# A change to a kernel

A Trainium2 kernel in raw Bass for eight cores. Each change is traced through the code before it is run; then its result is given, and at the end why.

## The inputs

From the reference program:

~~~python
D_MODEL = 2048
BATCH = 4
SEQ = 2048
DEPTH = 1
SSM_WIDTH = D_MODEL // 2
SSM_GROUP = 16
SSM_GROUPS = SSM_WIDTH // SSM_GROUP
SSM_STATE = 64
DT_MIN = 0.001
DT_MAX = 0.1
POOL_WIDTH = D_MODEL // 2
POOL_WINDOWS = (2, 4, 8, 16)
POOL_GROUP = POOL_WIDTH // len(POOL_WINDOWS)
N_BRANCH = 2
IN_WIDTH = SSM_WIDTH + POOL_WIDTH + N_BRANCH * D_MODEL
D_FF = 4 * D_MODEL
N_MOD = 6
LN_EPS = 1e-5
ALPHA = (2.0 * DEPTH) ** 0.25
BETA = (8.0 * DEPTH) ** -0.25
def setup_inputs(seed: int = 0) -> dict:
    key = jax.random.key(seed)
    ks = jax.random.split(key, 26)
    f32 = jnp.float32
    L = DEPTH
    def nrm(k, shape, scale):
        return jax.random.normal(k, shape, f32) * scale
    n_idx = jnp.arange(SSM_STATE, dtype=f32)
    return {
        'x': nrm(ks[0], (BATCH, SEQ, D_MODEL), 1.0),
        'c': nrm(ks[1], (BATCH, D_MODEL), 1.0),
        'w_ada': nrm(ks[2], (L, D_MODEL, N_MOD * D_MODEL), 0.5 * D_MODEL ** -0.5),
        'b_ada': nrm(ks[3], (L, N_MOD * D_MODEL), 0.02),
        'w_in': nrm(ks[4], (L, D_MODEL, IN_WIDTH), D_MODEL ** -0.5),
        'lam_re': -0.5 + nrm(ks[5], (L, SSM_GROUPS, SSM_STATE), 0.01),
        'lam_im': math.pi * n_idx + nrm(ks[6], (L, SSM_GROUPS, SSM_STATE), 0.01),
        'log_dt': jax.random.uniform(ks[7], (L, SSM_GROUPS), f32,
                                     math.log(DT_MIN), math.log(DT_MAX)),
        'ssm_b_re': nrm(ks[8], (L, SSM_GROUPS, SSM_STATE, SSM_GROUP), (2.0 * SSM_GROUP) ** -0.5),
        'ssm_b_im': nrm(ks[9], (L, SSM_GROUPS, SSM_STATE, SSM_GROUP), (2.0 * SSM_GROUP) ** -0.5),
        'ssm_c_re': nrm(ks[10], (L, SSM_GROUPS, SSM_GROUP, SSM_STATE), (2.0 * SSM_STATE) ** -0.5),
        'ssm_c_im': nrm(ks[11], (L, SSM_GROUPS, SSM_GROUP, SSM_STATE), (2.0 * SSM_STATE) ** -0.5),
        'ssm_d': nrm(ks[12], (L, SSM_WIDTH), 1.0),
        'w_glu_val': nrm(ks[13], (L, SSM_WIDTH, D_MODEL), BETA * SSM_WIDTH ** -0.5),
        'w_glu_gate': nrm(ks[14], (L, SSM_WIDTH, D_MODEL), SSM_WIDTH ** -0.5),
        'w_pool': nrm(ks[15], (L, len(POOL_WINDOWS), POOL_GROUP, POOL_GROUP), POOL_GROUP ** -0.5),
        'pool_scale': 1.0 + nrm(ks[16], (L, POOL_WIDTH), 0.1),
        'w_pool_out': nrm(ks[17], (L, POOL_WIDTH, D_MODEL), BETA * POOL_WIDTH ** -0.5),
        'w_out': nrm(ks[18], (L, D_MODEL, D_MODEL), BETA * D_MODEL ** -0.5),
        'ln1_g': 1.0 + nrm(ks[19], (L, D_MODEL), 0.02),
        'ln1_b': nrm(ks[20], (L, D_MODEL), 0.02),
        'w_ff1': nrm(ks[21], (L, D_MODEL, D_FF), D_MODEL ** -0.5),
        'w_ff2': nrm(ks[22], (L, D_FF, D_MODEL), BETA * D_FF ** -0.5),
        'ln2_g': 1.0 + nrm(ks[23], (L, D_MODEL), 0.02),
        'ln2_b': nrm(ks[24], (L, D_MODEL), 0.02),
    }
~~~

## The kernel

This version passes the check below. Parts that the changes do not touch are left out, as marked.

~~~python
import numpy as np
from contextlib import ExitStack
import concourse.bass as bass
import concourse.mybir as mybir
from concourse.bass_utils import run_bass_kernel_spmd
F32 = mybir.dt.float32
BF16 = mybir.dt.bfloat16
I32 = mybir.dt.int32
ALU = mybir.AluOpType
AF = mybir.ActivationFunctionType
AX = mybir.AxisListType
D = 2048
T = 1024
DFF = 8192
KB = 1024
ALPHA = float(2.0 ** 0.25)
EPS = 1e-5
TWO_PI = float(2.0 * np.pi)
SIN_SCALE = TWO_PI * 0.9999995
# ... lines 20 to 30 stand in the diff
        return [(f, half) for f in range(8) for half in range(2)] + rest
    if qd:
        return [(f, half) for f in range(16) for half in range(2)]
    head = [(f, 0) for f in range(8)] + [(f, 1) for f in range(8)]
    return head + [(f, half) for f in range(8, 16) for half in range(2)]
def last_ff2_order():
    return [(nb, j) for j in (0, 1) for nb in range(3)] + [(3, 0), (3, 1)] + [(nb, j) for j in range(2, 8) for nb in range(4)]
def ff2_order(qd):
    return last_ff2_order() if qd == 3 else [(nb, j) for nb in range(4) for j in range(8)]
class Psum:
    def __init__(self):
        self.at = {}
        self.uses = [0] * 8
        self.turn = 0
        self.skip = None
    def claim(self, *key):
        b = self.turn
        if b == self.skip:
            b = (b + 1) % 8
        self.turn = (b + 1) % 8
        self.at[key] = (b, self.uses[b])
        self.uses[b] += 1
def psum_plan():
# ... lines 54 to 82 left out
        if j:
            for n2 in range(2):
                p.claim("uo", j - 1, n2)
    for b in range(8):
        p.claim("ugo", b)
        p.claim("so", b, 0)
        p.claim("so", b, 1)
        for g2 in range(2):
            p.claim("xc", b, g2)
            p.claim("tu", b, g2)
        for name in s5_ada(b):
            p.claim(*name)
        p.claim("z", b)
    for k8 in range(8):
# ... lines 97 to 117 stand in the diff
    for nb in range(4):
        for j in range(4, 8):
            p.claim("wo", nb, j)
            if j == 6:
                for q in range(4):
                    p.claim("tr2", nb, q)
    for qd in range(4):
        for n, (f, half) in enumerate(ff1_order(qd)):
            p.claim("f1", qd, f, half)
            if qd == 0 and n in (0, 2, 4, 6):
                for q in range(4):
                    p.claim("tr2", 4 + n // 2, q)
        for nb, j in ff2_order(qd):
            p.claim("f2", qd, nb, j)
    return p.at
def weight_plan():
    order = [(("ada", i), i % 2) for i in range(8)] + [(("wu", 0), 0), (("wu", 1), 1)]
    order += [(name, n % 2) for n, name in enumerate(S5_ADA + [("wq", 0), ("wq", 1)])]
# ... lines 136 to 142 stand in the diff
    ring = [(kind, qd, k) for qd in (1, 2, 3) for kind in ("f1", "f2") for k in range(4)]
    ring.remove(("f2", 3, 1))
    order += [(name, (2, 0, 1)[n % 3]) for n, name in enumerate(ring)]
    order.insert(-2, (("f2", 3, 1), 4))
    got, reach, holder = {}, [0] * 5, [None] * 5
    holder[3] = ("gb", 3)
    holder[4] = ("f1 first half",)
    for name, b in order:
        reach[b] += 32 if name[0] == "glu" else 16
        got[name] = (b, reach[b], holder[b])
        holder[b] = name
    return got
def last_group(name):
    kind = name[0]
    if kind == "ada":
        return ("ada",)
    if kind in ("adac", "g1", "g2"):
# ... lines 160 to 164 left out
    if kind == "wpool":
        return ("pw", 7, 1)
    if kind == "glu":
        return ("gate", name[1], 7)
    if kind in ("ga", "po", "gb"):
# ... lines 170 to 177 left out
def wsrc(w, r0, nrows, c0, ncols):
    return w[r0:r0 + nrows, c0:c0 + ncols].rearrange("(kc p) n -> p kc n", p=128)
def build():
    nc = bass.Bass("TRN2", target_bir_lowering=False)
    def din(name, shape, dt=F32):
        return nc.dram_tensor(name, list(shape), dt, kind="ExternalInput").ap()
    x_own = din("x_own", [T, D])
    x_prev = din("x_prev", [T, D])
    c_row = din("c_row", [D])
    flag_d = din("flag", [128, 1])
    w_ada = din("w_ada", [D, 6 * D])
    b_ada = din("b_ada", [1, 6 * D])
    w_in = din("w_in", [D, 6144])
# ... lines 191 to 198 left out
    w_val = din("w_glu_val", [1024, D])
    w_gate = din("w_glu_gate", [1024, D])
    w_pool = din("w_pool", [1024, 256])
    pool_scale = din("pool_scale", [1024])
    w_pool_out = din("w_pool_out", [1024, D])
    w_out = din("w_out", [D, D])
    ln1_g = din("ln1_g", [1, D])
    ln1_b = din("ln1_b", [1, D])
    w_ff1 = din("w_ff1", [D, DFF])
    w_ff2 = din("w_ff2", [DFF, D])
    ln2_g = din("ln2_g", [1, D])
    ln2_b = din("ln2_b", [1, D])
# ... lines 211 to 215 left out
    out_d = nc.dram_tensor("out", [T, D], F32, kind="ExternalOutput").ap()
# ... lines 217 to 219 left out
    with es:
        def sb(shape, dtype, name):
            return es.enter_context(nc.sbuf_tensor("s_" + name, list(shape), dtype))
# ... lines 223 to 236 left out
        pscale = sb([128, 8], F32, "pscale")
# ... lines 238 to 250 left out
        bank_free = [sem("bank_free%d" % i) for i in range(8)]
# ... lines 252 to 286 left out
        pooled_rdy = sem("pooled_rdy")
# ... lines 288 to 302 left out
        BIG, RB = 64 * KB, 152 * KB
        def carve(base, off, n, dt):
            return at_kb(base + off, n, dt)
        def fb(b):
            return bank[b][:]
# ... lines 308 to 351 left out
        class ScanTiles:
            def __init__(self, region, base):
# ... lines 354 to 361 left out
                self.zt = carve(region, base + 20608, 2048, BF16).rearrange("p (j q g2 h) -> p j q g2 h", j=8, q=4, g2=2)
# ... lines 363 to 372 left out
        qsT = carve(BIG, 16 * KB, 16 * KB, BF16).rearrange("p (k n) -> p k n", k=8)
# ... lines 374 to 377 left out
        mg1 = [at_kb((186 + 2 * i) * KB, 2 * KB, F32) for i in range(4)]
        mg2 = [at_kb(o * KB, 2 * KB, F32) for o in (164, 166, 184, 194)]
# ... lines 380 to 391 left out
        def full(e, *key):
            b, n = at[key]
            e.wait_ge(bank_full[b], n + 1)
            return b
        def evicted(e, *keys):
            most = {}
            for key in keys:
                b, n = at[key]
                most[b] = max(most.get(b, 0), n + 1)
            for b in sorted(most):
                e.wait_ge(bank_free[b], most[b])
# ... lines 403 to 408 left out
        def pe_program(t):
            def claim(*key):
                b, n = at[key]
                if n:
                    t.wait_ge(bank_free[b], n)
                return b
            def group(key, n, lhs, rhs, cols=512):
                b = claim(*key)
                for kc in range(n):
                    i = t.matmul(fb(b)[:, 0:cols], lhsT=lhs(kc), rhs=rhs(kc), start=(kc == 0), stop=(kc == n - 1))
                i.then_inc(bank_full[b], 1)
            def weights(*name):
                i, reach, _ = wat[name]
                t.wait_ge(w_ld[i], reach)
                return wb[i]
            def tr32(b, col0, in_ap, npart):
                return t.transpose(out=fb(b)[:, col0:col0 + npart], in_=in_ap, identity=identf[0:npart, 0:npart])
            def ada_columns(*name):
                w = weights(*name)
                b = claim(*name)
                for m in range(4):
                    for kc in range(16):
                        i = t.matmul(fb(b)[:, m:m + 1], lhsT=w[:, kc, m * 128:(m + 1) * 128], rhs=crep[:, kc, 0:1], start=(kc == 0), stop=(kc == 15))
                i.then_inc(bank_full[b], 1)
            def ada_row(*name):
                w = weights(*name)
                group(name, 16, lambda kc: crep[:, kc, :], lambda kc: w[:, kc, :])
# ... lines 436 to 464 left out
            def matrices_in():
                t.wait_ge(mats_rdy, 1)
                for r in range(2):
                    for g8 in range(4):
                        b = claim("minT", r, g8)
                        for gi in range(8):
                            i = t.transpose(out=bb(b)[:, gi * 128:(gi + 1) * 128], in_=Rm[r][:, g8 * 8 + gi, :], identity=identb[:])
                        i.then_inc(bank_full[b], 1)
            def toeplitz(g4):
                pr = slice(64 * (g4 % 2), 64 * (g4 % 2) + 64)
                b = claim("toep", g4)
                for gi in range(4):
                    gq = (g4 // 2) * 4 + gi
                    cols = slice(gi * 128, (gi + 1) * 128)
                    t.matmul(fb(b)[:, cols], lhsT=Rm[0][pr, gq, :], rhs=Cre[pr, gq, :], start=True, stop=False)
                    i = t.matmul(fb(b)[:, cols], lhsT=Rm[1][pr, gq, :], rhs=Cimn[pr, gq, :], start=False, stop=True)
                i.then_inc(bank_full[b], 1)
            for n in range(8):
                w = weights("ada", n).rearrange("p a b -> p (a b)").rearrange("p (k n) -> p k n", k=4)
                for m in range(16):
                    for kc in range(4):
                        i = t.matmul(fb(ab)[:, 16 * n + m:16 * n + m + 1], lhsT=w[:, kc, m * 128:(m + 1) * 128],
# ... lines 487 to 503 left out
            def u_rows(kind, j, h, w):
                for n2 in range(2):
                    group((kind, j, n2), 16, lambda kc: h[:, kc, :], lambda kc: w[n2][:, kc, :])
            def scan_in(kind, b8, U, tm):
# ... lines 508 to 510 left out
                for gi in range(8):
                    i = t.transpose(out=bb(b)[:, gi * 128:(gi + 1) * 128], in_=U[:, 8 * b8 + gi].rearrange("p i h -> p (i h)"), identity=identb[:])
                i.then_inc(bank_full[b], 1)
                evicted(t, ("ug" + kind, b8))
                for ri in range(2):
                    b = claim("s" + kind, b8, ri)
                    for gi in range(4):
                        for g2 in range(2):
                            rows = slice(64 * g2, 64 * g2 + 64)
                            i = t.matmul(fb(b)[rows, gi * 128:(gi + 1) * 128], lhsT=MinT[:, 4 * b8 + gi, ri, rows], rhs=tm.ug[:, 2 * gi + g2, :], start=True, stop=True)
                    i.then_inc(bank_full[b], 1)
            wu = [weights("wu", 0), weights("wu", 1)]
# ... lines 523 to 540 left out
            stage_end(t, 2, pe_end)
            for b8 in range(8):
                scan_in("o", b8, Uown, to)
                for g2 in range(2):
                    pr = slice(64 * g2, 64 * g2 + 64)
                    b = claim("xc", b8, g2)
                    t.wait_ge(x_rdy, b8 + 1)
                    for gi in range(4):
                        cols = slice(gi * 128, (gi + 1) * 128)
                        t.matmul(fb(b)[:, cols], lhsT=to.xre[pr, gi, :], rhs=Cre[pr, 4 * b8 + gi, :], start=True, stop=False)
                        i = t.matmul(fb(b)[:, cols], lhsT=to.xim[pr, gi, :], rhs=Cimn[pr, 4 * b8 + gi, :], start=False, stop=True)
                    i.then_inc(bank_full[b], 1)
                    b = claim("tu", b8, g2)
                    for gi in range(4):
# ... lines 555 to 564 stand in the diff
                    i = t.transpose(out=bb(b)[:, j * 128:(j + 1) * 128], in_=to.zt[:, j].rearrange("p q g h -> p (q g h)"), identity=identb[:])
                i.then_inc(bank_full[b], 1)
            stage_end(t, 3, pe_end)
            for k8 in range(8):
                w = weights("wq", k8 // 4)
                ms = slice((k8 % 4) * 128, (k8 % 4 + 1) * 128)
                for half in range(2):
                    group(("uq", k8, half), 16, lambda kc: w[:, kc, ms], lambda kc: HT[:, kc, half * 512:(half + 1) * 512])
# ... lines 573 to 585 stand in the diff
                    evicted(t, ("z", 7))
                for i in range(8):
# ... lines 588 to 597 stand in the diff
                for i in range(8):
                    m, hs = i // 2, slice((i % 2) * 512, (i % 2 + 1) * 512)
                    group(("po", mb, i), 8, lambda kc: w[:, kc, m * 128:(m + 1) * 128], lambda kc: qsT[:, kc, hs])
                w = weights("gb", mb)
# ... lines 602 to 609 stand in the diff
                for m in range(16):
                    if nb == 0 and j == 0 and m % 12 == 0:
                        t.wait_ge(merged_rdy, 24 if m == 0 else 32)
                    i = t.matmul(fb(b), lhsT=merged[:, j, m, :], rhs=w[:, m, :], start=(m == 0), stop=(m == 15))
                i.then_inc(bank_full[b], 1)
            def norm_transposes(j):
                t.wait_ge(norm_rdy, j + 1)
                transposes("tr2", j, nb2[j % 2], 4)
            for nb in range(4):
                for j in range(4):
                    w_out_group(nb, j)
            for nb in range(4):
                for j in range(4, 8):
                    w_out_group(nb, j)
                    if j == 6:
                        norm_transposes(nb)
            for qd in range(4):
                for n, (f, half) in enumerate(ff1_order(qd)):
                    w = weights("f1", qd, f // 4)
# ... lines 629 to 631 left out
                    group(("f1", qd, f, half), 16, lambda kc: w[:, kc, fs], lambda kc: h2T[:, 4 * half:4 * half + 4, kc, :])
                    if qd == 0 and n in (0, 2, 4, 6):
                        norm_transposes(4 + n // 2)
                for n, (nb, j) in enumerate(ff2_order(qd)):
                    w = weights("f2", qd, nb)
                    b = claim("f2", qd, nb, j)
                    for f in range(16):
                        if n == 0 and f in (0, 12):
                            t.wait_ge(act_rdy, 32 * qd + (24 if f == 0 else 32))
                        i = t.matmul(fb(b), lhsT=aT[:, f, j * 128:(j + 1) * 128], rhs=w[:, f, :], start=(f == 0), stop=(f == 15))
                    i.then_inc(bank_full[b], 1)
        def act_program(s):
# ... lines 644 to 650 left out
            small(bcA[2][0:32, :], sc_re.rearrange("(gq g2) o p -> gq (g2 o p)", g2=2), bc_ld[2])
            small(bcA[3][0:32, :], sc_im.rearrange("(gq g2) o p -> gq (g2 o p)", g2=2), bc_ld[3])
# ... lines 653 to 656 left out
            small(bst[0:32, :], b_ada[0, 0:2 * D].rearrange("(r p) -> r p", p=128), vec_ld)
            small(bst[32:64, :], b_ada[0, 3 * D:5 * D].rearrange("(r p) -> r p", p=128), vec_ld)
            b = full(s, "c")
            s.activation(out=cact, in_=fb(b)[:, 0:16], func=AF.Silu).then_inc(bank_free[b], 1)
# ... lines 661 to 666 left out
            trig(1, 1, out=m8[:], in_=a_t, func=AF.Exp, scale=8.0)
            trig(2, 2, out=magn, in_=kdec, func=AF.Exp, scale=-1.0)
            trig(3, 2, out=mag, in_=kdec, func=AF.Exp)
            trig(4, 3, out=LTs, in_=msin, func=AF.Sin, scale=-SIN_SCALE)
            trig(5, 4, out=LTc, in_=mcos, func=AF.Sin, scale=-SIN_SCALE, bias=HALF_PI)
            trig(6, 5, out=TS, in_=whole, func=AF.Sin, scale=-SIN_SCALE)
            trig(7, 6, out=TC, in_=TC, func=AF.Sin, scale=-SIN_SCALE, bias=HALF_PI)
            for r in range(2):
                for g8 in range(4):
                    b = full(s, "minT", r, g8)
                    s.activation(out=MinT[:, g8 * 8:(g8 + 1) * 8, r, :], in_=bb(b).rearrange("p (g m) -> p g m", g=8), func=AF.Copy).then_inc(bank_free[b], 1)
            def deviation(k):
                j = k % 8
                s.wait_ge(var_rdy, k + 1)
                s.activation(out=sdv[:, j:j + 1], in_=mv[:, j, 1:2], func=AF.Sqrt, bias=EPS).then_inc(std_rdy, 1)
            def evict_transposes(kind, j, dst, scale, bias):
                for q in (0, 2):
                    b = full(s, kind, j, q)
                    for kk in range(4):
                        kc = 4 * q + kk
                        i = s.activation(out=dst(kc), in_=bb(b)[:, kk * 128:(kk + 1) * 128], func=AF.Identity, scale=scale[:, kc:kc + 1], bias=bias[:, kc:kc + 1])
                    i.then_inc(bank_free[b], 1)
            def modulated(kind, j, dst):
                b = full(s, kind, j, 0)
                for kc in range(8):
                    i = s.activation(out=dst(kc), in_=bb(b)[:, kc * 128:(kc + 1) * 128], func=AF.Identity, scale=sc1p[:, kc:kc + 1], bias=modA[:, 0, kc:kc + 1])
                i.then_inc(bank_free[b], 1)
            def normal(k, kind):
# ... lines 695 to 698 left out
                s.activation(out=nbf[j % 2], in_=xt[k % 3], func=AF.Identity, scale=rstd[:, j:j + 1], bias=nmr[:, j:j + 1]).then_inc(nbf_rdy, 1)
            def evict_u(kind, j, U):
                b = full(s, kind, j, 0)
                s.activation(out=U[:, 0:32, j, :], in_=fb(b).rearrange("p (g h) -> p g h", g=32), func=AF.Copy).then_inc(bank_free[b], 1)
            def evict_ug(kind, b8, tm):
# ... lines 704 to 708 left out
                s.activation(out=tm.ug.rearrange("p g c -> p (g c)"), in_=bb(b), func=AF.Copy).then_inc(bank_free[b], 1)
# ... lines 710 to 744 left out
            for b8 in range(8):
                evict_ug("o", b8, to)
                for g2 in range(2):
                    q = 2 * b8 + g2
                    b = full(s, "tu", b8, g2)
                    s.wait_ge(x_rdy, b8 + 1)
                    if q:
                        s.wait_ge(z_rdy, q)
                    s.activation(out=tmpC, in_=fb(b), func=AF.Copy).then_inc(bank_free[b], 1)
                    evicted(s, ("xc", b8, g2))
                    s.activation(out=sqb, in_=to.ysb, func=AF.Square).then_inc(sq_rdy, 1)
                    s.wait_ge(garg_rdy, q + 1)
                    s.activation(out=to.sg, in_=sqb, func=AF.Sigmoid, scale=GELU_C).then_inc(gsig_rdy, 1)
                b = full(s, "z", b8)
                s.activation(out=zT[:, b8, :], in_=bb(b), func=AF.Copy).then_inc(bank_free[b], 1)
            stage_end(s, 3, act_end)
            for k8 in range(8):
# ... lines 762 to 771 stand in the diff
            for mb in range(4):
                for i in range(8):
                    if i >= 2:
                        evicted(s, ("val", mb, i - 2))
                    elif mb:
                        s.wait_ge(merged_rdy, 8 * (mb - 1) + 7 + i)
                    sigmoid(i, "gate", mb, i)
                for i in range(8):
                    if i >= 2:
                        s.wait_ge(ga_used, 8 * mb + i - 1)
                    else:
                        evicted(s, ("val", mb, 6 + i))
                    sigmoid(i, "ga", mb, i)
                if mb:
                    s.wait_ge(merged_rdy, 8 * mb)
                for i in range(8):
                    b = full(s, "po", mb, i)
                    s.activation(out=tmpB[:, i // 2, (i % 2) * 512:(i % 2 + 1) * 512], in_=fb(b), func=AF.Copy).then_inc(bank_free[b], 1)
                for i in range(8):
# ... lines 791 to 794 left out
                    sigmoid(i, "gb", mb, i)
            def normalise(j):
# ... lines 797 to 800 left out
                s.activation(out=nb2[j % 2], in_=xres[:, j, :], func=AF.Identity, scale=rstd[:, j:j + 1], bias=nmr[:, j:j + 1]).then_inc(norm_rdy, 1)
# ... lines 802 to 808 left out
            for qd in range(4):
                for i, (f, half) in enumerate(ff1_order(qd)):
# ... lines 811 to 814 left out
                    s.activation(out=rl[n % 2], in_=fb(b), func=AF.Relu).then_inc(bank_free[b], 1)
# ... lines 816 to 820 left out
            for j in range(8):
                deviation(24 + j)
                s.wait_ge(fshift_rdy, j + 1)
                s.activation(out=xres[:, j, :], in_=xres[:, j, :], func=AF.Identity, scale=rstd[:, j:j + 1], bias=nmr[:, j:j + 1]).then_inc(fact_rdy, 1)
        def dve_program(v):
# ... lines 826 to 831 left out
            def ada_columns_add(row, k, *name):
                b = full(v, *name)
                i = v.tensor_tensor(out=modA[:, row, 4 * k:4 * k + 4], in0=fb(b)[:, 0:4], in1=bcol[:, row, 4 * k:4 * k + 4], op=ALU.add)
                i.then_inc(bank_free[b], 1)
            def ada_row_add(n, dst, *name):
                b = full(v, *name)
                v.wait_ge(bada_ld[n % 2], 16 * (n // 2 + 1))
                v.tensor_tensor(out=dst, in0=fb(b), in1=bada[n % 2][:], op=ALU.add).then_inc(bank_free[b], 1)
# ... lines 840 to 851 left out
            v.tensor_copy(out=lll, in_=fb(b)[:, 0:96]).then_inc(bank_free[b], 1)
# ... lines 853 to 871 left out
            for n, dst in enumerate((bre, bim, Cq_re, Cq_im)):
                b = full(v, "perm", n)
                v.tensor_copy(out=dst, in_=fb(b).rearrange("p (h g) -> p g h", h=16)).then_inc(bank_free[b], 1)
            b = full(v, "vec")
            v.tensor_copy(out=lnA[:].rearrange("p a b -> p (a b)"), in_=fb(b)[:, 16:48])
            v.tensor_copy(out=pscale[:], in_=fb(b)[:, 48:56])
            v.tensor_copy(out=bcol[:].rearrange("p a b -> p (a b)"), in_=fb(b)[:, 128:192])
            v.tensor_copy(out=dvec[:], in_=fb(b)[:, 64:128]).then_inc(bank_free[b], 1)
# ... lines 880 to 927 left out
            def triangle(g4):
                b = full(v, "toep", g4)
                tg = Tsb.rearrange("p (q two) n -> p q two n", two=2)[:, (g4 // 2) * 4:(g4 // 2) * 4 + 4, g4 % 2, :]
                v.tensor_tensor(out=tg, in0=fb(b).rearrange("p (a b) -> p a b", a=4), in1=maskT[:].unsqueeze(1).broadcast_to([128, 4, 128]), op=ALU.mult).then_inc(bank_free[b], 1)
# ... lines 932 to 934 left out
            step(v.tensor_reduce(out=modA[:, 0:2, :], in_=fb(b)[:, 0:128].rearrange("p (r q m) -> p r m q", r=2, q=4), axis=AX.X, op=ALU.add))
            settled()
            v.tensor_tensor(out=modA[:, 0:2, :], in0=modA[:, 0:2, :], in1=bcol[:, 0:2, :], op=ALU.add).then_inc(bank_free[b], 1)
# ... lines 938 to 966 left out
            def modulated(kind, j, dst):
# ... lines 968 to 970 left out
                i.then_inc(bank_free[b], 1)
            def evict_transposes(kind, j, dst, scale, bias):
                for q in (1, 3):
                    b = full(v, kind, j, q)
                    for kk in range(4):
                        kc = 4 * q + kk
                        i = v.tensor_scalar(out=dst(kc), in0=bb(b)[:, kk * 128:(kk + 1) * 128], scalar1=scale[:, kc:kc + 1], scalar2=bias[:, kc:kc + 1], op0=ALU.mult, op1=ALU.add)
                    i.then_inc(bank_free[b], 1)
            def evict_u(kind, j, U):
                b = full(v, kind, j, 1)
                v.tensor_copy(out=U[:, 32:64, j, :], in_=fb(b).rearrange("p (g h) -> p g h", g=32)).then_inc(bank_free[b], 1)
            def scan(kind, b8, tm):
                gqs = slice(4 * b8, 4 * b8 + 4)
                b_re, b_im = at["s" + kind, b8, 0][0], at["s" + kind, b8, 1][0]
                s_re = fb(b_re).rearrange("p (g c) -> p g c", g=4)
                s_im = fb(b_im).rearrange("p (g c) -> p g c", g=4)
# ... lines 987 to 995 left out
                v.tensor_tensor(out=tm.t1, in0=s_im, in1=tcd, op=ALU.mult).then_inc(bank_free[b_im], 1)
                v.tensor_tensor(out=tm.t2, in0=s_re, in1=tsd, op=ALU.mult).then_inc(bank_free[b_re], 1)
# ... lines 998 to 1006 left out
                for gi in range(4):
                    for w_, v_ in ((tm.wre, tm.vre), (tm.wim, tm.vim)):
                        m8c = m8[:, 4 * b8 + gi:4 * b8 + gi + 1].broadcast_to([128, 128])
                        if kind == "p":
                            step(v.tensor_tensor_scan(out=w_[:, gi, 1:129], data0=m8c, data1=v_[:, gi, :], initial=w_[:, gi, 0:1], op0=ALU.mult, op1=ALU.add))
                        else:
                            step(v.tensor_tensor_scan(out=w_[:, gi, 1:129], data0=v_[:, gi, :], data1=m8c, initial=w_[:, gi, 0:1], op0=ALU.add, op1=ALU.mult))
# ... lines 1014 to 1081 left out
            for b8 in range(8):
                scan("o", b8, to)
                for g2 in range(2):
                    q = 2 * b8 + g2
                    b = full(v, "xc", b8, g2)
                    evicted(v, ("tu", b8, g2))
                    v.tensor_tensor(out=to.ysb, in0=fb(b), in1=tmpC, op=ALU.add).then_inc(bank_free[b], 1)
                    v.wait_ge(sq_rdy, q + 1)
                    step(v.tensor_scalar(out=sqb, in0=sqb, scalar1=0.044715, scalar2=1.0, op0=ALU.mult, op1=ALU.add))
                    settled()
                    v.tensor_tensor(out=sqb, in0=sqb, in1=to.ysb, op=ALU.mult).then_inc(garg_rdy, 1)
                    if g2 == 0 and b8:
                        evicted(v, ("z", b8 - 1))
                    v.wait_ge(gsig_rdy, q + 1)
                    v.tensor_tensor(out=to.zt[:, :, :, g2, :].rearrange("p j q h -> p q j h"), in0=to.sg.rearrange("p (q j h) -> p q j h", q=4, j=8),
# ... lines 1097 to 1115 stand in the diff
                    pads = (pA, pB)
                    settled()
                    for lvl, s_ in enumerate((1, 2, 4, 8)[:gi + 1]):
                        dst = pads[lvl % 2]
                        if s_ < 8:
                            step(v.tensor_tensor(out=dst[:, s_:8, :], in0=cur[:, s_:8, :], in1=cur[:, 0:8 - s_, :], op=ALU.add))
                            step(v.tensor_tensor(out=dst[:, 0:s_, 1:130], in0=cur[:, 0:s_, 1:130], in1=cur[:, 8 - s_:8, 0:129], op=ALU.add))
                        else:
                            step(v.tensor_tensor(out=dst[:, :, 1:130], in0=cur[:, :, 1:130], in1=cur[:, :, 0:129], op=ALU.add))
                        settled()
                        cur = dst
                    oth = pads[(gi + 1) % 2]
                    v.wait_ge(rct_ld, 16 * (gi + 1))
                    step(v.tensor_tensor(out=oth[:, :, 2:130], in0=cur[:, :, 2:130], in1=rct, op=ALU.mult))
# ... lines 1130 to 1144 stand in the diff
                    evicted(v, ("gb", mb, i), ("po", mb, i))
                    step(v.tensor_tensor(out=gate[i % 2], in0=gate[i % 2], in1=cell(tmpB, i), op=ALU.mult))
# ... lines 1147 to 1154 stand in the diff
            settled()
            step(v.tensor_tensor(out=B2[:], in0=B2[:], in1=modA[:, 2, :], op=ALU.add))
            settled()
            v.tensor_tensor(out=G2[:], in0=G2[:], in1=lnA[:, 0, :], op=ALU.mult).then_inc(g2b2_rdy, 1)
            v.wait_ge(g2b2_rdy, 1)
            def residual_add(n, nb, j):
                ns = slice(nb * 512, (nb + 1) * 512)
                if nb == 0:
                    v.wait_ge(xres_ld[j], 16)
                b = full(v, "wo", nb, j)
                v.tensor_tensor(out=tq[n % 4], in0=fb(b), in1=mg1[nb], op=ALU.mult).then_inc(bank_free[b], 1)
                evicted(v, ("wo", nb, j))
                step(v.scalar_tensor_tensor(out=xres[:, j, ns], in0=xres[:, j, ns], scalar=ALPHA, in1=tq[n % 4], op0=ALU.mult, op1=ALU.add))
            def norm_part(j):
# ... lines 1169 to 1192 left out
            def mlp_add(n, qd, nb, j):
                ns = slice(nb * 512, (nb + 1) * 512)
                b = full(v, "f2", qd, nb, j)
                v.tensor_tensor(out=tf[n % 4], in0=fb(b), in1=mg2[nb], op=ALU.mult).then_inc(bank_free[b], 1)
# ... lines 1197 to 1239 left out
        def pool_program(g):
            def load(name, *parts):
                i, _, before = wat[name]
                if before == ("ada", 6):
                    g.wait_ge(ada_read, 7)
                elif before is not None:
                    full(g, *last_group(before))
                for dst, src in parts:
                    g.dma_start(out=wb[i][:, dst, :] if not isinstance(dst, tuple) else wb[i][:, dst[0], dst[1]], in_=src).then_inc(w_ld[i], 16)
            every = slice(0, 16)
            low, high = slice(0, 8), slice(8, 16)
            for n in range(8):
                k, _, _ = wat["ada", n]
                if n >= 2:
                    g.wait_ge(ada_read, n - 1)
                g.dma_start(out=wb[k].rearrange("p a b -> p (a b)").rearrange("p (k n) -> p k n", k=4),
# ... lines 1256 to 1264 stand in the diff
            def glu_load(mb):
                load(("glu", mb), (low, wsrc(w_val, 0, 1024, mb * 512, 512)), (high, wsrc(w_gate, 0, 1024, mb * 512, 512)))
            glu_load(0)
            load(("wpool",), ((low, slice(0, 256)), w_pool.rearrange("(r p) n -> p r n", p=128)))
            for mb in range(4):
# ... lines 1270 to 1280 stand in the diff
                if qd == 1:
                    g.wait_ge(res_rdy, 8)
                for fb4 in range(4):
                    load(("f1", qd, fb4), (every, wsrc(w_ff1, 0, D, qd * 2048 + fb4 * 512, 512)))
                for nb in range(4):
                    load(("f2", qd, nb), (every, wsrc(w_ff2, qd * 2048, 2048, nb * 512, 512)))
        def sp_program(y):
            def small(out, in_, sem_):
                y.dma_start(out=out, in_=in_, allow_slow_non_contiguous=True).then_inc(sem_, 16)
            small(identf[:], identf_d, c_ld)
            small(lamA[0][0:32, :], lam_re.rearrange("(gq g2) p -> gq (g2 p)", g2=2), lam_ld)
            small(lamA[1][0:32, :], lam_im.rearrange("(gq g2) p -> gq (g2 p)", g2=2), lam_ld)
            small(ld2[0:32, :], log_dt.rearrange("(gq g2) -> gq g2", g2=2), lam_ld)
            small(kvec, kvec_d, lam_ld)
            small(bcA[0][0:32, :], sb_re.rearrange("(gq g2) p h -> gq (g2 p h)", g2=2), bc_ld[0])
            small(bcA[1][0:32, :], sb_im.rearrange("(gq g2) p h -> gq (g2 p h)", g2=2), bc_ld[1])
            small(iota, iota_d, tab_ld)
            small(maskT[:], maskT_d, tab_ld)
            small(flag[:], flag_d, tab_ld)
            def bias(n, name, n0):
                if n >= 2:
                    evicted(y, (("g1", "g2")[(n - 2) // 4], (n - 2) % 4))
                y.dma_start(out=bada[n % 2][:], in_=b_ada[:, n0:n0 + 512].broadcast_to([128, 512])).then_inc(bada_ld[n % 2], 16)
            for k in range(16):
                if k == 2:
                    y.wait_ge(mats_rdy, 1)
                if k >= 3:
                    y.wait_ge(nbf_rdy, k - 2)
                y.dma_start(out=xt[k % 3], in_=(xpv if k < 8 else xov)[:, k % 8, :]).then_inc(xt_ld[k % 3], 16)
            for k in range(4):
                bias(k, ("g1", k), 2 * D + k * 512)
            stage_end(y, 2, None)
            stage_end(y, 3, None)
            for gi in range(4):
                if gi:
                    y.wait_ge(pooled_rdy, 2 * gi)
                y.dma_start(out=rct, in_=rc_d[gi:gi + 1, :].rearrange("o (j c) -> o j c", j=8).broadcast_to([128, 8, 128])).then_inc(rct_ld, 16)
            for k in range(4):
                bias(4 + k, ("g2", k), 5 * D + k * 512)
            for j in range(8):
                if j == 0:
                    full(y, "gate", 3, 7)
                if j == 2:
                    full(y, "po", 3, 7)
                if j == 4:
                    y.wait_ge(merged_rdy, 32)
                y.dma_start(out=xres[:, j, :], in_=xov[:, j, :]).then_inc(xres_ld[j], 16)
            full(y, "wo", 1, 7)
            y.dma_start(out=ln1[0], in_=ln1_g.broadcast_to([128, D])).then_inc(ln1_ld, 16)
            y.dma_start(out=ln1[1], in_=ln1_b.broadcast_to([128, D])).then_inc(ln1_ld, 16)
            full(y, "f1", 3, 15, 1)
            i, reach, _ = wat["f2", 3, 3]
            y.wait_ge(w_ld[i], reach)
            y.dma_start(out=ln2[0], in_=ln2_g.broadcast_to([128, D])).then_inc(ln2_ld, 16)
            y.dma_start(out=ln2[1], in_=ln2_b.broadcast_to([128, D])).then_inc(ln2_ld, 16)
# ... lines 1336 to 1366 left out
def make_in_maps(inputs, cores=range(8)):
    f = lambda a: np.ascontiguousarray(np.asarray(a, dtype=np.float32))
    x = f(inputs["x"])
    shared = dict(
        w_ada=f(inputs["w_ada"][0]), b_ada=f(inputs["b_ada"][0]).reshape(1, -1), w_in=f(inputs["w_in"][0]),
# ... lines 1372 to 1382 left out
    zeros = np.zeros((T, D), np.float32)
    maps = []
    for core in cores:
        b, half = core // 2, core % 2
# ... lines 1387 to 1394 left out
def kernel(**inputs):
    nc = build()
    maps = make_in_maps(inputs)
    res = run_bass_kernel_spmd(nc, maps, core_ids=list(range(8)))
    out = np.empty((4, 2 * T, D), np.float32)
    for core in range(8):
        b, half = core // 2, core % 2
        out[b, half * T:(half + 1) * T] = np.asarray(res.results[core]["out"], dtype=np.float32)
    return out
~~~

## The check

Each version is built for the chip and then run in the instruction-level simulator with its race detector on. The run must end, and the outputs must be finite and agree with the reference within bounds. A version can fail by a data race, a semaphore race, a deadlock, NaN or inf, wrong values, a read of memory that it has not written, or a refusal by the build. The simulator fills memory that was never written with NaN and refuses most reads of bytes that still belong to an earlier tile. The race detector takes semaphore waits and drains, with what follows from them, as order. Queue order serves between TensorE's matmuls and transposes, except in the row-tile case below; on another engine it does not order a compute instruction's write after an earlier compute instruction's read, whatever the distance. It also counts as data races, when nothing orders them, two engines on one PSUM bank and 32-partition quadrant, reads included; two matmuls from different row tiles of one tiling mode into one bank and quadrant; and two Pool instructions in which different Q7 cores both read or both write the same 16 partitions, the cores being counted from each operand's start partition. A wait on an engine's compute instruction covers its earlier compute instructions. Most reads of SBUF or PSUM bytes last written under another tensor's name are refused, padding included.

## Change 1, to the kernel above

~~~diff
--- before.py
+++ after.py
@@ -20,11 +20,13 @@
 GELU_C = 1.5957691216057308
 HALF_PI = float(np.pi / 2)
 ROUND = float(1.5 * 2 ** 23)
-S5_ADA = [("adac", k) for k in range(8)] + [("g1", k) for k in range(4)]
-G2_AT = ((0,), (1, 2), (3,), ())
+S5_ADA = [("adac", k) for k in range(6)]
+MERGE_ADA = (((("adac", 6),), (("adac", 7),), (("g1", 0),)), ((("g1", 1),), (("g1", 2),), (("g1", 3),)),
+             ((("g2", 0),), (("g2", 1),), (("g2", 2),)), ((("g2", 3),), (), ()))
 def s5_ada(b8):
-    n = (3 * b8) // 2
-    return S5_ADA[n:(3 * b8 + 3) // 2]
+    return S5_ADA[b8:b8 + 1]
+def pooled_at(k8):
+    return {5: (0, 1), 6: (2, 3), 7: (4, 5, 6, 7)}.get(k8, ())
 def ff1_order(qd):
     if qd == 3:
         rest = [(f, 0) for f in range(8, 16)] + [(f, 1) for f in range(8, 16)]
@@ -97,21 +99,25 @@
         for half in range(2):
             p.claim("uq", k8, half)
         p.claim("ut", k8)
-    for k8 in range(8):
-        for half in range(2):
-            p.claim("pw", k8, half)
+        for k in pooled_at(k8):
+            for half in range(2):
+                p.claim("pw", k, half)
     for mb in range(4):
         for i in range(8):
             p.claim("val", mb, i)
             p.claim("gate", mb, i)
+        for name in MERGE_ADA[mb][0]:
+            p.claim(*name)
         for i in range(8):
             p.claim("ga", mb, i)
+        for name in MERGE_ADA[mb][1]:
+            p.claim(*name)
         for i in range(8):
             p.claim("po", mb, i)
         for i in range(8):
             p.claim("gb", mb, i)
-        for k in G2_AT[mb]:
-            p.claim("g2", k)
+        for name in MERGE_ADA[mb][2]:
+            p.claim(*name)
     for nb in range(4):
         for j in range(4):
             p.claim("wo", nb, j)
@@ -136,7 +142,8 @@
     order += [(("glu", 0), 2), (("wpool",), 0)]
     ring = []
     for mb in range(4):
-        ring += [("glu", mb), ("ga", mb), ("po", mb), ("gb", mb)] + [("g2", k) for k in G2_AT[mb]]
+        for name, more in ((("glu", mb), MERGE_ADA[mb][0]), (("ga", mb), MERGE_ADA[mb][1]), (("po", mb), ()), (("gb", mb), MERGE_ADA[mb][2])):
+            ring += [name] + list(more)
     order += [(name, (1, 0, 2)[n % 3]) for n, name in enumerate(ring[1:])]
     order += [(("wo", 0), 0), (("wo", 1), 2), (("wo", 2), 1), (("wo", 3), 3)]
     order += [((kind, 0, k), k % 2) for kind in ("f1", "f2") for k in range(4)]
@@ -555,10 +562,7 @@
                         i = t.matmul(fb(b)[:, gi * 128:(gi + 1) * 128], lhsT=to.ug[:, 2 * gi + g2, :], rhs=Tsb[:, 8 * b8 + 2 * gi + g2, :], start=True, stop=True)
                     i.then_inc(bank_full[b], 1)
                 for name in s5_ada(b8):
-                    if name[0] == "adac":
-                        ada_columns(*name)
-                    else:
-                        ada_row(*name)
+                    ada_columns(*name)
                 b = claim("z", b8)
                 t.wait_ge(z_rdy, 2 * b8 + 2)
                 for j in range(8):
@@ -573,13 +577,19 @@
                 if k8 == 0:
                     t.wait_ge(tail_rdy, 8)
                 group(("ut", k8), 16, lambda kc: w[:, kc, ms], lambda kc: tail[:, kc, :], cols=16)
-            w = weights("wpool")
-            for gi in range(4):
-                t.wait_ge(pooled_rdy, 2 * gi + 2)
-                for a in range(2):
+                for k in pooled_at(k8):
+                    wp = weights("wpool")
+                    gi, a = k // 2, k % 2
+                    t.wait_ge(pooled_rdy, 2 * gi + 2)
                     for half in range(2):
-                        group(("pw", 2 * gi + a, half), 2, lambda bs: w[:, 2 * gi + bs, a * 128:(a + 1) * 128],
+                        group(("pw", k, half), 2, lambda bs: wp[:, 2 * gi + bs, a * 128:(a + 1) * 128],
                               lambda bs: pooledT[:, 2 * gi + bs, half * 512:(half + 1) * 512])
+            def modulation(names):
+                for name in names:
+                    if name[0] == "adac":
+                        ada_columns(*name)
+                    else:
+                        ada_row(*name)
             for mb in range(4):
                 w = weights("glu", mb)
                 if mb == 0:
@@ -588,10 +598,12 @@
                     m, hs = i // 2, slice((i % 2) * 512, (i % 2 + 1) * 512)
                     group(("val", mb, i), 8, lambda kc: w[:, kc, m * 128:(m + 1) * 128], lambda kc: zT[:, kc, hs])
                     group(("gate", mb, i), 8, lambda kc: w[:, 8 + kc, m * 128:(m + 1) * 128], lambda kc: zT[:, kc, hs])
+                modulation(MERGE_ADA[mb][0])
                 w = weights("ga", mb)
                 for i in range(8):
                     m, hs = i // 2, slice((i % 2) * 512, (i % 2 + 1) * 512)
                     group(("ga", mb, i), 16, lambda kc: w[:, kc, m * 128:(m + 1) * 128], lambda kc: HT[:, kc, hs])
+                modulation(MERGE_ADA[mb][1])
                 w = weights("po", mb)
                 if mb == 0:
                     evicted(t, *[("pw", k8, half) for k8 in range(8) for half in range(2)])
@@ -602,8 +614,7 @@
                 for i in range(8):
                     m, hs = i // 2, slice((i % 2) * 512, (i % 2 + 1) * 512)
                     group(("gb", mb, i), 16, lambda kc: w[:, kc, m * 128:(m + 1) * 128], lambda kc: HT[:, kc, hs])
-                for k in G2_AT[mb]:
-                    ada_row("g2", k)
+                modulation(MERGE_ADA[mb][2])
             def w_out_group(nb, j):
                 w = weights("wo", nb)
                 b = claim("wo", nb, j)
@@ -762,10 +773,10 @@
                 for half in range(2):
                     b = full(s, "uq", k8, half)
                     s.activation(out=upT[:, k8, 4 * half:4 * half + 4, 2:130], in_=fb(b).rearrange("p (j c) -> p j c", j=4), func=AF.Copy).then_inc(bank_free[b], 1)
-            for k8 in range(8):
-                for half in range(2):
-                    b = full(s, "pw", k8, half)
-                    s.activation(out=qsT[:, k8, half * 512:(half + 1) * 512], in_=fb(b), func=AF.Identity, scale=pscale[:, k8:k8 + 1]).then_inc(bank_free[b], 1)
+                for k in pooled_at(k8):
+                    for half in range(2):
+                        b = full(s, "pw", k, half)
+                        s.activation(out=qsT[:, k, half * 512:(half + 1) * 512], in_=fb(b), func=AF.Identity, scale=pscale[:, k:k + 1]).then_inc(bank_free[b], 1)
             def sigmoid(i, *key):
                 b = full(s, *key)
                 s.activation(out=gate[i % 2], in_=fb(b), func=AF.Sigmoid).then_inc(bank_free[b], 1)
@@ -1097,19 +1108,17 @@
                                     in1=to.ysb.rearrange("p (q j h) -> p q j h", q=4, j=8), op=ALU.mult).then_inc(z_rdy, 1)
                     v.wait_ge(z_rdy, q + 1)
                 for name in s5_ada(b8):
-                    if name[0] == "adac":
-                        ada_columns_add(2 + name[1] // 4, name[1] % 4, *name)
-                    else:
-                        ada_row_add(name[1], mg1[name[1]], *name)
+                    ada_columns_add(2 + name[1] // 4, name[1] % 4, *name)
             stage_end(v, 3, dve_end)
             step(v.memset(pA, 0.0))
             step(v.memset(pB, 0.0))
-            for k8 in range(8):
+            def history(k8):
                 b = full(v, "ut", k8)
                 v.tensor_scalar(out=upT[:, k8, :, 0:2], in0=fb(b)[:, 0:16].rearrange("p (j c) -> p j c", j=8), scalar1=flag[:, 0:1], scalar2=None, op0=ALU.mult).then_inc(bank_free[b], 1)
             for gi in range(4):
                 for a in range(2):
                     k8 = 2 * gi + a
+                    history(k8)
                     u_ = upT[:, k8]
                     cur = u_
                     evicted(v, ("uq", k8, 0), ("uq", k8, 1), ("ut", k8))
@@ -1130,15 +1139,26 @@
                     settled()
                     v.tensor_tensor(out=pooledT[:, k8, :].rearrange("p (j c) -> p j c", j=8), in0=oth[:, :, 2:130], in1=u_[:, :, 2:130], op=ALU.subtract).then_inc(pooled_rdy, 1)
                     v.wait_ge(pooled_rdy, k8 + 1)
+            def modulation(names):
+                for name in names:
+                    k = name[1]
+                    if name[0] == "adac":
+                        ada_columns_add(2 + k // 4, k % 4, *name)
+                    elif name[0] == "g1":
+                        ada_row_add(k, mg1[k], *name)
+                    else:
+                        ada_row_add(4 + k, mg2[k], *name)
             for mb in range(4):
                 cell = lambda tile, i: tile[:, i // 2, (i % 2) * 512:(i % 2 + 1) * 512]
                 for i in range(8):
                     b = full(v, "val", mb, i)
                     evicted(v, ("gate", mb, i))
                     v.tensor_tensor(out=cell(tmpA, i), in0=fb(b), in1=gate[i % 2], op=ALU.mult).then_inc(bank_free[b], 1)
+                modulation(MERGE_ADA[mb][0])
                 for i in range(8):
                     evicted(v, ("ga", mb, i), ("val", mb, i))
                     v.tensor_tensor(out=cell(tmpA, i), in0=cell(tmpA, i), in1=gate[i % 2], op=ALU.mult).then_inc(ga_used, 1)
+                modulation(MERGE_ADA[mb][1])
                 v.wait_ge(ga_used, 8 * mb + 8)
                 for i in range(8):
                     half = slice(4 * (i % 2), 4 * (i % 2) + 4)
@@ -1147,8 +1167,7 @@
                     settled()
                     v.tensor_tensor(out=merged[:, half, 4 * mb + i // 2, :], in0=gate[i % 2].rearrange("p (j c) -> p j c", j=4),
                                     in1=cell(tmpA, i).rearrange("p (j c) -> p j c", j=4), op=ALU.add).then_inc(merged_rdy, 1)
-                for k in G2_AT[mb]:
-                    ada_row_add(4 + k, mg2[k], "g2", k)
+                modulation(MERGE_ADA[mb][2])
             step(v.tensor_scalar(out=G2[:], in0=modA[:, 3, :], scalar1=1.0, scalar2=None, op0=ALU.add))
             settled()
             step(v.tensor_tensor(out=B2[:], in0=lnA[:, 1, :], in1=G2[:], op=ALU.mult))
@@ -1256,9 +1275,11 @@
                             in_=wsrc(w_ada, n % 4 * 512, 512, n // 4 * D, D)).then_inc(w_ld[k], 16)
             for n2 in range(2):
                 load(("wu", n2), (every, wsrc(w_in, 0, D, n2 * 512, 512)))
-            for name in S5_ADA:
-                row, k = (3 + name[1] // 4, name[1] % 4) if name[0] == "adac" else (2, name[1])
-                load(name, (every, wsrc(w_ada, 0, D, row * D + k * 512, 512)))
+            def modulation(names):
+                for name in names:
+                    row = {"adac": 3 + name[1] // 4, "g1": 2, "g2": 5}[name[0]]
+                    load(name, (every, wsrc(w_ada, 0, D, row * D + name[1] % 4 * 512, 512)))
+            modulation(S5_ADA)
             for mb in range(2):
                 load(("wq", mb), (every, wsrc(w_in, 0, D, 1024 + mb * 512, 512)))
             g.wait_ge(x_rdy, 8)
@@ -1270,11 +1291,12 @@
                 c0 = mb * 512
                 if mb:
                     glu_load(mb)
+                modulation(MERGE_ADA[mb][0])
                 load(("ga", mb), (every, wsrc(w_in, 0, D, 2048 + c0, 512)))
+                modulation(MERGE_ADA[mb][1])
                 load(("po", mb), (low, wsrc(w_pool_out, 0, 1024, c0, 512)))
                 load(("gb", mb), (every, wsrc(w_in, 0, D, 4096 + c0, 512)))
-                for k in G2_AT[mb]:
-                    load(("g2", k), (every, wsrc(w_ada, 0, D, 5 * D + k * 512, 512)))
+                modulation(MERGE_ADA[mb][2])
             for nb in range(4):
                 load(("wo", nb), (every, wsrc(w_out, 0, D, nb * 512, 512)))
             for qd in range(4):
~~~

### Trace

1. The hunks in order.
   - Top: `S5_ADA` shrinks to adac 0..5. `MERGE_ADA` replaces `G2_AT`, holding adac 6, 7, all g1 and all g2. `pooled_at` is new.
   - `psum_plan`: "pw" claims move into the k8 loop, and the moved modulation names are claimed inside the mb loop.
   - `weight_plan`: the ring gains the moved names, changing wb slots and w_ld counts.
   - TensorE: stage 3 uses only `ada_columns`. "pw" goes inside the k8 loop, and `modulation` runs three times per mb.
   - ScalarE: "pw" evictions move into the k8 loop, writing qsT.
   - VectorE: `history(k8)` replaces the separate ut loop, and `modulation` writes modA, mg1 and mg2 in the merge.
   - Pool: the loads are reordered to match.
   - `sp_program` has no hunk. Its bada, rct and xres loads are as printed.

2. PSUM plan against TensorE. For each b8 the plan gives ugo, so, so, (xc, tu) twice, s5_ada(b8), z, and the program claims in that order. b8 = 0 gives adac 0, b8 = 5 gives adac 5, and b8 = 6 and 7 give empty slices. In stage 4, k8 = 0 claims uq 0, uq 1, ut. k8 = 5 adds pw 0 and 1 (two halves each), and k8 = 7 adds pw 4..7. In mb = 0 the order is val/gate, adac 6, ga, adac 7, po, gb, g1 0; in mb = 3 it is val/gate, g2 3, ga, po, gb. Plan and program agree, so the bank numbers are consistent.

3. Weight slots. S5_ADA plus wq is eight names on n % 2: adac 0 in slot 0, adac 5 in slot 1, wq 0 in 0, wq 1 in 1. Then glu 0 takes slot 2 and wpool slot 0. The ring after glu 0 has 25 names over (1, 0, 2): adac 6 → 1, ga 0 → 0, adac 7 → 2, po 0 → 1, gb 0 → 0, g1 0 → 2, glu 1 → 1, and at the end ga 3 → 0, po 3 → 2, gb 3 → 1. Pool issues in that same order, so each w_ld count is reached by its own load. wo 0 follows ga 3, wo 1 follows po 3 and wo 2 follows gb 3, each behind `full(g, *last_group(before))`. Some `last_group` lines are left out, including those for the modulation names; nothing below rests on them.

4. wpool timing. Can TensorE ask for wpool at k8 = 5 before Pool can load it? The slot's previous holder is wq 0, which serves k8 = 0..3 through `weights("wq", k8 // 4)`. Pool reaches the wpool load after `g.wait_ge(x_rdy, 8)` and glu 0, both fed by stage 3. No cycle appears there.

5. Bias rows for the moved g1 names. `ada_row_add(k, mg1[k], *name)` for g1 waits `bada_ld[n % 2], 16 * (n // 2 + 1)`. SP supplies these with `for k in range(4): bias(k, ("g1", k), 2 * D + k * 512)`, and that loop stands before `stage_end(y, 2, None)`, `stage_end(y, 3, None)` and the rct loads. In `bias`, `if n >= 2: evicted(y, (("g1", "g2")[(n - 2) // 4], (n - 2) % 4))`. So:
   - bias 0 and 1 are issued at once, giving bada_ld 16 on each of the two semaphores;
   - bias 2 waits for the eviction of ("g1", 0);
   - bias 3 waits for the eviction of ("g1", 1).

   Previously g1 0 was evicted by VectorE during stage 3. Now it is the last modulation of mb = 0, and g1 1 is the first of mb = 1. What else does SP owe while it waits?

6. The following SP work is `y.dma_start(out=rct, ...).then_inc(rct_ld, 16)` for gi = 0..3. VectorE needs it in the pooling loop: `v.wait_ge(rct_ld, 16 * (gi + 1))`, so value 16 at gi = 0, a = 0, k8 = 0. That loop is complete before VectorE's `for mb in range(4)` begins. The chain is therefore:
   - VectorE at k8 = 0 waits for rct_ld 16;
   - SP issues the first rct load only after bias 2, which waits for bank_free of g1 0;
   - g1 0's bank_free increment is in `ada_row_add`, called from `modulation(MERGE_ADA[0][2])`, after the pooling loop on the same VectorE stream.

   The printed lines form a closed cycle with no timing in it.

7. Could another increment release SP's wait? `evicted` takes `b, n = at[key]` and waits for `bank_free[b]` at n + 1. Each claim yields one bank_free increment from its evictor, and TensorE's `claim` waits for `bank_free[b]` at n before reusing the bank. Count n + 1 on that bank is thus the eviction of g1 0 itself. TensorE cannot even compute it: it is behind `t.wait_ge(pooled_rdy, 2)` at k8 = 5, and pooled_rdy comes from the pooling that VectorE has not finished. Could rct_ld be raised elsewhere? Its only printed increment is the SP load. SP's own place in the barriers does not help, since the bias loop precedes them.

8. What the other engines do meanwhile. VectorE stops inside k8 = 0 with ut 0 evicted and ut 1 not. TensorE goes on for some k8 steps until a bank held by an unevicted ut, or pooled_rdy, stops it at k8 = 5 at the latest. ScalarE then waits on bank_full. Pool has issued glu 0 and wpool if their waits are met, and adac 6 waits for wq 1's last group. Nothing outside the cycle feeds it, so the run cannot end.

9. Does a fault come earlier than this point? In stage 3 the change only drops g1 and two adac groups. The remaining ada_columns write PSUM columns 0..3 and VectorE reads 0:4 after `full`, as each group is waited on. `history(0)` waits `full(v, "ut", 0)`, then writes upT[:, 0, :, 0:2], and the following `evicted(v, ("uq", 0, 0), ("uq", 0, 1), ("ut", 0))` orders that write and ScalarE's upT writes before the reads. TensorE and ScalarE touch the banks of the plan, each behind bank_full or bank_free. No race is met before the stop.

10. The remaining new accesses lie past the stop. For qsT, ScalarE writes row k after `full(s, "pw", k, half)`, and TensorE waits `evicted` on all 16 pw keys before po 0. For G2 and B2, modA rows 2 and 3 are complete once adac 7 is added in mb = 0, well before their use after the merge. These close, but are not reached.

11. Forecast. The riskiest item decides it: the g1 evictions moved behind the pooling, while SP still waits for g1 0 before issuing the rct loads that the pooling needs. The cycle SP → g1 0 eviction → VectorE pooling → rct_ld → SP holds on every schedule, and no earlier fault was found. The version should hang early in stage 4, during the first pooling step.

Verdict before the run: it deadlocks (chance of passing: 2 in 100).

### Result

The version deadlocked.

~~~text
DeadlockException: Deadlock detected!
simulate(): machine quiescent with 5 timeline(s) still parked — deadlock:
  Core 0: ACT waits for PE, PE waits for ACT.
  Core 0: ACT is stuck at I-11596 (EventSemaphore, just before kernel.py:775): bank_full6 (Sem106) is 25 and must be >= 26. PE I-3183 (Matmult, kernel.py:425) would add 1, but comes 16 instructions after I-3167, where PE is stuck; 64 more instructions would add to it.
  Core 0: PE is stuck at I-3167 (EventSemaphore, just before kernel.py:425): bank_free6 (Sem114) is 24 and must be >= 25. ACT I-11597 (Activation, kernel.py:775) would add 1, but comes 1 instruction after I-11596, where ACT is stuck; 65 more instructions would add to it.
  Core 0: SP is stuck at I-15857 (EventSemaphore, just before kernel.py:1325): bank_free3 (Sem111) is 26 and must be >= 35. ACT I-11603 (Activation, kernel.py:779) would add 1, but comes 7 instructions after I-11596, where ACT is stuck; 63 more instructions would add to it.
  Core 0: PL is stuck at I-15687 (EventSemaphore, just before kernel.py:1267): bank_full0 (Sem100) is 26 and must be >= 29. PE I-3218 (Matmult, kernel.py:425) would add 1, but comes 51 instructions after I-3167, where PE is stuck; 64 more instructions would add to it.
  Core 0: DVE is stuck at I-13866 (EventSemaphore, just before kernel.py:1138): rct_ld (Sem134) is 0 and must be >= 16. SP I-15867 (DMACopy, kernel.py:1339) would add 16, but comes 10 instructions after I-15857, where SP is stuck; 3 more instructions would add to it.
~~~

## Trying a fix

Step 6 found this cycle. SP's bank_free3 wait for 35 is g1 0's eviction in bias 2, with DVE's rct_ld at 0 behind it. Bank 6 is held by ut 1, which DVE has not evicted, so PE, ACT and Pool park. Biases 2 and 3 must follow the rct loads.

~~~diff
--- before.py
+++ after.py
@@ -1330,5 +1330,5 @@
                     y.wait_ge(nbf_rdy, k - 2)
                 y.dma_start(out=xt[k % 3], in_=(xpv if k < 8 else xov)[:, k % 8, :]).then_inc(xt_ld[k % 3], 16)
-            for k in range(4):
+            for k in range(2):
                 bias(k, ("g1", k), 2 * D + k * 512)
             stage_end(y, 2, None)
@@ -1338,4 +1338,6 @@
                     y.wait_ge(pooled_rdy, 2 * gi)
                 y.dma_start(out=rct, in_=rc_d[gi:gi + 1, :].rearrange("o (j c) -> o j c", j=8).broadcast_to([128, 8, 128])).then_inc(rct_ld, 16)
+            for k in (2, 3):
+                bias(k, ("g1", k), 2 * D + k * 512)
             for k in range(4):
                 bias(4 + k, ("g2", k), 5 * D + k * 512)
~~~

SP now needs only pooled_rdy between its rct loads, and the pooling needs no g1 eviction. The bada order and counts stay the same; bias 7 waits for g2 1 in mb = 2, before the xres loads wait for gate 3. What remains is a fault the hang hid: ScalarE now writes qsT while upT and tail are still in use, and some of their addresses are left out. Chance of passing: 82 in 100.

The patched version passed the check.

The run confirms that the hang is gone and that it hid no fault that the check finds; the patched version was not run on a chip. The patch cures the cycle and adds no wait. It gives up nothing of the change, as bias 2 could never load before the pooling. The forecast's worry about `qsT` did not come true. That ut 1 holds bank 6 rests on counting claims, with part of `psum_plan` left out, and is only likely.

## Why change 1 failed

The rule: a queue stopped at a wait issues nothing behind it, so a wait may stand only before work that the awaited event does not need. It rests on the code and on the message. Before the change g1 was evicted in stage 3, ahead of the pooling, so SP got past `bias` in time. A chip would hang too: the Trainium skill's page Debugging Trainium Hangs lists unsatisfiable semaphore waits as a cause.

The trace in hindsight. A statement in step 9 is false: stage 3 does not only drop g1 and two adac groups, since `S5_ADA[b8:b8 + 1]` also moves adac 2 to 5 to other b8 steps (adac 2 to 5 now stand at b8 = 2 to 5, each later than before). The verdict does not turn on it. Steps 5 and 6 decided it and hold.

Recounted: the ring has 25 names after glu 0, gb 3 falls in slot 1, and `pooled_at` places the 16 pw claims. Claims numbered from 0 at `("uq", 0, 0)` put g1 0 at 82, after 40 of stage 4 and 42 of mb = 0. Step 8 expected TensorE to stop by k8 = 5; the counts put it likely at `("uq", 4, 1)`, claim 13, within that bound.

Step 3 is wrong that nothing below rests on the left-out `last_group` lines: step 8 has Pool wait for wq 1's last group, which likely comes from one of them. The message agrees: the count that Pool wants on bank 0 fits claim 31, `("ut", 7)`. Step 4 found no cycle at wpool, and Pool likely got past that load.

The accesses of step 10 were not reached in the first run. The patched version reached them and passed.

To carry over. When a producer's work is moved later in one engine's program, check every other queue that waits for its eviction, and list what that queue must still issue behind the wait: here SP's `bias` wait held back the `rct` loads that the work before the new place needs.
